# A change to a kernel

A Trainium2 kernel in raw Bass. Each change is traced through the code before it is run; then its result is given, and at the end why.

## The inputs

From the reference program:

~~~python
D_MODEL = 1024
BATCH = 1
SEQ = 512
DEPTH = 1
DEC_BATCH = 8
DEC_SEQ = 4
PAST_LEN = 4096
PAGE_SIZE = 128
RET_HEADS = 4
RET_DK = 128
RET_DV = 128
GLA_HEADS = 4
GLA_DK = 64
GLA_DV = 128
GLA_GATE_RANK = 16
GLA_GATE_TAU = 16.0
D_FF = 2816
CONV_WIDTH = 3
CHUNK = 64
ROPE_BASE = 10000.0
EPS = 1e-6
SPLIT_SIZES = (RET_HEADS * RET_DK, RET_HEADS * RET_DK, RET_HEADS * RET_DV, RET_HEADS * RET_DV,
               GLA_HEADS * GLA_DK, GLA_HEADS * GLA_DK, GLA_HEADS * GLA_DV, GLA_HEADS * GLA_DV,
               GLA_GATE_RANK, D_MODEL, D_MODEL)
D_IN = (2 * RET_HEADS * RET_DK + 2 * RET_HEADS * RET_DV + 2 * GLA_HEADS * GLA_DK
        + 2 * GLA_HEADS * GLA_DV + GLA_GATE_RANK + 2 * D_MODEL)
kernel_name = 'hybrid_retention_gla_convffn_step'
_drawn_inputs = setup_inputs
def setup_inputs(seed: int = 0) -> dict:
    key = jax.random.key(seed)
    ks = jax.random.split(key, 24)
    f32 = jnp.float32
    def nrm(k, shape, scale):
        return jax.random.normal(k, shape, f32) * scale
    def gain(k, shape):
        return 1.0 + 0.02 * jax.random.normal(k, shape, f32)
    return {
        'x_prompt': nrm(ks[0], (BATCH, SEQ, D_MODEL), 1.0),
        'x_sample': nrm(ks[1], (DEC_BATCH, DEC_SEQ, D_MODEL), 1.0),
        'state_ret': nrm(ks[2], (DEPTH, DEC_BATCH, RET_HEADS, RET_DK, RET_DV), 0.3),
        'state_gla': nrm(ks[3], (DEPTH, DEC_BATCH, GLA_HEADS, GLA_DK, GLA_DV), 0.3),
        'cache_conv': nrm(ks[4], (DEPTH, DEC_BATCH, CONV_WIDTH - 1, D_FF), 1.0),
        'ln1': gain(ks[5], (DEPTH, D_MODEL)),
        'w_in': nrm(ks[6], (DEPTH, D_MODEL, D_IN), D_MODEL ** -0.5),
        'w_gate_up': nrm(ks[7], (DEPTH, GLA_GATE_RANK, GLA_HEADS * GLA_DK), GLA_GATE_RANK ** -0.5),
        'b_gate_up': nrm(ks[8], (DEPTH, GLA_HEADS * GLA_DK), 0.1),
        'g_ret': gain(ks[9], (DEPTH, RET_HEADS * RET_DV)),
        'g_gla': gain(ks[10], (DEPTH, GLA_HEADS * GLA_DV)),
        'w_ret_out': nrm(ks[11], (DEPTH, RET_HEADS * RET_DV, D_MODEL), (RET_HEADS * RET_DV) ** -0.5),
        'w_gla_out': nrm(ks[12], (DEPTH, GLA_HEADS * GLA_DV, D_MODEL), (GLA_HEADS * GLA_DV) ** -0.5),
        'w_o': nrm(ks[13], (DEPTH, D_MODEL, D_MODEL), D_MODEL ** -0.5),
        'ln2': gain(ks[14], (DEPTH, D_MODEL)),
        'w_up': nrm(ks[15], (DEPTH, D_MODEL, 2 * D_FF), D_MODEL ** -0.5),
        'conv_w': nrm(ks[16], (DEPTH, CONV_WIDTH, D_FF), CONV_WIDTH ** -0.5),
        'conv_b': nrm(ks[17], (DEPTH, D_FF), 0.02),
        'w_down': nrm(ks[18], (DEPTH, D_FF, D_MODEL), D_FF ** -0.5),
        'ln_f': gain(ks[19], (D_MODEL,)),
    }
def setup_inputs(seed=0):
    import zlib
    import numpy as np
    out = dict(_drawn_inputs(seed))
    spreads = {}
    factors = {'g_ret': 8.0, 'g_gla': 8.0, 'ln2': 2.74, 'conv_b': 5.473, 'ln_f': 2.84}
    for name, (base, spread) in spreads.items():
        noise = np.random.default_rng([zlib.crc32(name.encode()), seed]).standard_normal(out[name].shape)
        drawn = base * np.exp(spread * noise) if base else spread * noise
        out[name] = __import__('jax').numpy.asarray(drawn.astype(out[name].dtype))
    for name, factor in factors.items():
        out[name] = (out[name] * factor).astype(out[name].dtype)
    return out
~~~

## The kernel

This version passes the check below. Parts that the changes do not touch are left out, as marked.

~~~python
from contextlib import ExitStack
import numpy as np
import concourse.bass as bass
from concourse import mybir
F32 = mybir.dt.float32
F32R = mybir.dt.float32r
U32 = mybir.dt.uint32
ALU = mybir.AluOpType
ACT = mybir.ActivationFunctionType
P = 128
D_MODEL, SEQ, DEC_BATCH, DEC_SEQ, PAST_LEN = 1024, 512, 8, 4, 4096
HEADS, RET_DK, DV, GLA_DK, RANK = 4, 128, 128, 64, 16
D_FF, CONV_WIDTH, CHUNK, EPS = 2816, 3, 64, 1e-6
NS = DEC_BATCH * DEC_SEQ
NT = SEQ + NS
HALF = NT // 2
NJ = SEQ // P
NC = SEQ // CHUNK
KD = D_MODEL // P
# ... lines 20 to 24 left out
MG = MR + D_MODEL
# ... lines 26 to 49 left out
def constants():
# ... lines 51 to 57 left out
    scale = RET_DK ** -0.5
# ... lines 59 to 63 left out
    for h in range(HEADS):
        c2[:NS, C2_DS + NS * h:C2_DS + NS * (h + 1)] = same * gamma[h] ** (s[None, :] - s[:, None]) * scale
        c2[:, C2_QD + NS * h:C2_QD + NS * (h + 1)] = gamma[h] ** (s % DEC_SEQ + 1)
        c2[:, C2_TL + h] = gamma[h] ** (P - 1 - j) * scale
        c2[:NS, C2_TLS + h] = gamma[h] ** (DEC_SEQ - 1 - s % DEC_SEQ) * scale
        gap = j[None, :] - j[:, None]
        decay[:, h, 0] = np.where(gap >= 0, gamma[h] ** np.maximum(gap, 0) * scale, 0.0)
# ... lines 71 to 82 left out
class Steps:
    def __init__(self, eng, sem):
        self.eng, self.sem, self.n, self.off = eng, sem, 0, 0
# ... lines 86 to 88 left out
    def wait(self):
        self.eng.wait_ge(self.sem, self.off + self.n)
def aux_uses():
    names = ["ln1", ("x", NJ)] + [("x", j) for j in range(NJ)]
    names += [s[0] if len(s) == 1 and s[0] in ("rstd1", "vec", "cache") else s for s in middle_order() if s[0] in PSUM_STEPS]
    names += ["rstd2"] + [("tail", i) for i in range(3)] + [("y", f) for f in range(MD)]
    names += [("ya", 0), ("ya", 1)] + [("yb", f) for f in range(MD, KD)]
    return {n: k for k, n in enumerate(names)}
PSUM_STEPS = ("rstd1", "vec", "cache", "v", "z", "zs", "b", "kt", "gs", "gt", "gu", "gx", "go", "gw", "gn", "rk", "rs", "ro", "rw", "rp", "rn")
def middle_order():
    after = {
        (1, 0): [("vec",)], (1, 1): [("cache",)], (2, 1): [("sc",)], (3, 1): [("la",), ("v", 0)],
        (4, 0): [("v", 1)], (4, 1): [("b", 0), ("v", 2), ("ex", 0), ("ws", 0), ("ws", 1)],
        (5, 0): [("v", 3)], (5, 1): [("kt", 0), ("ws", 2), ("gs", 0), ("rope", 0)],
        (6, 0): [("gu", 0), ("gt", 0), ("rope", 1)], (6, 1): [("go", 0), ("rope", 2)],
        (7, 0): [("b", 1), ("rope", 3)], (7, 1): [("ex", 1), ("rope", 4)],
# ... lines 105 to 130 left out
    for u in range(U_GATE):
        for j in ((1,) if HEAD_UNITS[u][0] == "ga" else (0, 1)):
# ... lines 133 to 139 left out
            if (u, j) == (1, 1):
                order.append(("rstd1",))
# ... lines 142 to 147 left out
def build(nc, A, O):
# ... lines 149 to 152 left out
    T = NT * 4
# ... lines 154 to 164 left out
    y_nat = at("y_nat", [P, NJ, D_MODEL], 0)
# ... lines 166 to 173 left out
    y_smp = at("y_smp", [NS, D_MODEL], a0 + 5 * AB)
    assert a0 + 5 * AB + D_MODEL * 4 + T <= a0 + 2 * KD * T
# ... lines 176 to 179 left out
    rstd = at("rstd", [P, NT], o)
# ... lines 181 to 186 left out
    VB = (NJ + 1) * HEADS * DV * 4
    vg = at("vg", [P, NJ, HEADS * DV], vg_o)
    vgs = at("vgs", [NS, HEADS * DV], vg_o + NJ * 2048)
    vr_o = vg_o + VB
    vr = at("vr", [P, NJ, HEADS * DV], vr_o)
    vrs = at("vrs", [NS, HEADS * DV], vr_o + NJ * 2048)
    C = vr_o + VB
    yhi = at("yhi", [P, 2 * HEADS, NT], C, F32R)
    ylo = at("ylo", [P, 2 * HEADS, NT], C + 8 * T, F32R)
    x_nat = at("x_nat", [P, NJ, D_MODEL], C)
    x_smp = at("x_smp", [NS, D_MODEL], C + NJ * D_MODEL * 4)
    cache = at("cache", [2 * DEC_BATCH, D_FF], C + (NJ + 1) * D_MODEL * 4)
# ... lines 199 to 201 left out
    gst = at("gst", [P, 2, NC, DV], g)
    az = at("az", [P, NJ, 256], g)
    azs = at("azs", [NS, 256], g + 4096); g += 8192
    s0g = at("s0g", [P, DEC_BATCH, DV], g); g += 4096
    ktn = at("ktn", [P, NJ, P], g); g += 2048
    kts = at("kts", [NS, P], g); g += 512
    gvm = at("gvm", [3 * NS, DEC_BATCH, DV], g, F32R); g += 4096
# ... lines 209 to 215 left out
    s0r = [at(f"s0r{i}", [P, DEC_BATCH, DV], o + i * 4096) for i in range(2)]
# ... lines 217 to 229 left out
    rsp = at("rsp", [P, NJ - 1, DV], o + NJ * P * 4)
# ... lines 231 to 236 left out
    grs2 = [grs, at("grs1", [P, NT], C + 11 * T)]
# ... lines 238 to 243 left out
    gv3 = at("gv3", [3 * NS, DV], o_sc + 2 * T, F32R)
# ... lines 245 to 248 left out
    rvm = at("rvm", [3 * NS, DEC_BATCH, DV], vg_o + 2560, F32R)
    rv3 = at("rv3", [3 * NS, DV], vg_o + 7424, F32R)
    assert 7424 + DV * 4 <= VB
    rqs = at("rqs", [P, NS], vg_o + 6656)
    rss = at("rss", [NS, NS], vg_o + 6784)
    rst = at("rst", [P, DV], vg_o + 6912)
# ... lines 255 to 296 left out
    osq = [at("osq0", [P, NT], f + 3 * T), at("osq1", [P, NT], a0 + 5 * AB + D_MODEL * 4)]
# ... lines 298 to 302 left out
    eps = c1[:, C1_EPS:C1_EPS + 1]
# ... lines 304 to 309 left out
    def halves(t):
        return t.rearrange("p (a b) -> p a b", a=2)
    def bank(name, b):
        return ax[:, 2 * (USE[name] % 2) + b, :]
    def bank2(name):
        k = 2 * (USE[name] % 2)
        return ax[:, k:k + 2, 0:HALF]
    def sem(name):
        return ctx.enter_context(nc.semaphore(name))
# ... lines 319 to 322 left out
    w0_in = [sem(f"w0_in{c}") for c in range(NJ)]
    landed = [sem(f"landed{s}") for s in range(2)]
    hi_ready, lo_ready = sem("hi_ready"), sem("lo_ready")
    hi0_part, lo0_part = sem("hi0_part"), sem("lo0_part")
    hi1_part = sem("hi1_part")
    filled = [sem(f"filled{j}") for j in range(2)]
    drained = [sem(f"drained{j}") for j in range(2)]
    aux_filled = [sem(f"aux_filled{j}") for j in range(2)]
    aux_drained = [sem(f"aux_drained{j}") for j in range(2)]
    part_done, part_added = sem("part_done"), sem("part_added")
    sum_begun = [sem(f"sum_begun{i}") for i in range(4)]
    sum_done = [sem(f"sum_done{i}") for i in range(4)]
    ring_in = [sem(f"ring_in{i}") for i in range(RING)]
    first2_in = sem("first2_in")
    b_hi, b_lo, t_ready = map(sem, ("b_hi", "b_lo", "t_ready"))
    finx_ready = sem("finx_ready")
    gap_clear = sem("gap_clear")
    act_step, dve_step, pool_step = sem("act_step"), sem("dve_step"), sem("pool_step")
    n_hi, n_lo = sem("n_hi"), sem("n_lo")
# ... lines 342 to 348 stand in the diff
    z_abs, ln_done, la_ready = sem("z_abs"), sem("ln_done"), sem("la_ready")
    b_gap, decays, qkd_ready = sem("b_gap"), sem("decays"), sem("qkd_ready")
    s0g_in, s0g_out, gst_out = map(sem, ("s0g_in", "s0g_out", "gst_out"))
    gvm_ready, rvm_ready = sem("gvm_ready"), sem("rvm_ready")
    qbs_ready = sem("qbs_ready")
    k3_high, k3_ready = sem("k3_high"), sem("k3_ready")
    osq_done, o_ready = sem("osq_done"), sem("o_ready")
    swapped, qk_ready = sem("swapped"), sem("qk_ready")
    dec_in = [sem(f"dec_in{i}") for i in range(2)]
    s0r_in = [sem(f"s0r_in{i}") for i in range(2)]
    s0r_out = [sem(f"s0r_out{i}") for i in range(2)]
    rst_out = sem("rst_out")
    rqd_ready = sem("rqd_ready")
    silu_done, y_prod, y_hi, y_lo = map(sem, ("silu_done", "y_prod", "y_hi", "y_lo"))
    vs_begun = [sem(f"vs_begun{i}") for i in range(4)]
    vs_done = [sem(f"vs_done{i}") for i in range(4)]
    gs_begun = [sem(f"gs_begun{i}") for i in range(4)]
    gs_done = [sem(f"gs_done{i}") for i in range(4)]
    ghi_part, glo_part = sem("ghi_part"), sem("glo_part")
# ... lines 368 to 370 left out
    ext_prev, ext_saved = sem("ext_prev"), sem("ext_saved")
    cb_first, conv_done, gelu_done, gl_scaled = map(sem, ("cb_first", "conv_done", "gelu_done", "gl_scaled"))
# ... lines 373 to 475 left out
    def aux_wait_drained(eng, name):
        k = USE[name]
        eng.wait_ge(aux_drained[k % 2], k // 2 + 1)
# ... lines 479 to 484 left out
    def drained_sem(name):
        return aux_drained[USE[name] % 2]
# ... lines 487 to 489 left out
    LAST_AUX = [n for n in USE if USE["rstd2"] - 2 <= USE[n] < USE["rstd2"]]
# ... lines 491 to 496 left out
    def vdst(h):
        big, small = (vg, vgs) if h < HEADS else (vr, vrs)
        c = (h % HEADS) * DV
        return big[:, :, c:c + DV], small[:, c:c + DV]
# ... lines 501 to 626 left out
    def _(pool):
        st = Steps(pool, pool_step)
        def values(v3, v, h, last_ready):
            x = v[:, h * DV:(h + 1) * DV]
            pool.wait_ge(*last_ready)
            st.did(pool.tensor_copy(v3[0:NS, :], x))
            st.wait()
            st.did(pool.tensor_copy(v3[2 * NS:3 * NS, :], x))
            st.wait()
            st.did(pool.tensor_tensor(v3[NS:2 * NS, :], x, v3[0:NS, :].bitcast(F32), ALU.subtract))
            st.wait()
        def spread(out, v3, ready):
            pool.tensor_tensor(out[:, :, :], v3[:, :].bitcast(F32).unsqueeze(1).to_broadcast([3 * NS, DEC_BATCH, DV]),
                               c2[0:3 * NS, C2_BM:C2_BM + DEC_BATCH].unsqueeze(2).to_broadcast([3 * NS, DEC_BATCH, DV]),
# ... lines 641 to 668 left out
        pool.wait_ge(rstd_ready, 1)
# ... lines 670 to 778 left out
        def up_pair(i):
# ... lines 780 to 789 left out
            for j in range(2):
                pool.wait_ge(gelu_done, i * 2 + j + 1)
                pool.tensor_tensor(gl[j][:, :], gl[j][:, :], rstd[:, :], ALU.mult).then_inc(gl_scaled, 1)
# ... lines 793 to 817 left out
        pool.wait_ge(rst_out, 64)
    @block.scalar
    def _(act):
        st = Steps(act, act_step)
        def run(out, in_, func, done, **kw):
            return act.activation(out, in_, func, **kw).then_inc(done, 1)
        def hi(u, s, landed_count, slot_free=None):
            act.wait_ge(landed[s], landed_count - (32 if s == 0 else 0))
            if slot_free is not None:
                act.wait_ge(*slot_free)
            c = RANK if u == U_GA else UC
            run(whi[s][:, :, 0:c], raw[s][:, :, 0:c], ACT.Copy, hi_ready)
        act.dma_start(lnrow[:, :], A["ln1"][0].rearrange("(r p) -> r p", p=P)).then_inc(ln1_in, 16)
        aux_wait_filled(act, "ln1")
        run(ln1[:, :], bank("ln1", 0)[:, 0:KD], ACT.Copy, drained_sem("ln1"))
        def square(f, places):
            n = squares[0]
            if n > 1:
                act.wait_ge(acc_done, n - 1)
# ... lines 837 to 845 stand in the diff
            run(whi[0][:, ks, :], raw[0][:, ks, :], ACT.Copy, hi0_part if c < NJ - 1 else hi_ready)
        norms = 0
        for s in ORDER:
            k = s[0]
            if s == ("split", 1):
                act.wait_ge(landed[1], 32)
                run(whi[1][:, 0:4, :], raw[1][:, 0:4, :], ACT.Copy, hi1_part)
                run(whi[1][:, 4:8, :], raw[1][:, 4:8, :], ACT.Copy, hi_ready)
            elif k == "split":
                u = s[1]
                hi(u, u % 2, 32 * (u // 2 + 1), (filled[1], fills(1, u - 2)) if u >= 2 else None)
            elif k == "n1":
                aux_wait_drained(act, "ln1")
                aux_wait_drained(act, ("x", NJ))
                first_high(0)
                for c in range(NJ):
                    f = 2 * c
                    aux_wait_filled(act, ("x", c))
                    run(resid[:, f, 0:SEQ], bank(("x", c), 0), ACT.Copy, x_kept)
                    act.wait_ge(x_kept, c + 1)
                    run(nhi[:, f, :], resid[:, f, :], ACT.Copy, n_hi, scale=ln1[:, f:f + 1])
                    aux_wait_drained(act, ("x", c))
                    run(nhi[:, f + 1, :], resid[:, f + 1, :], ACT.Copy, n_hi, scale=ln1[:, f + 1:f + 2])
                    if c < NJ - 1:
                        first_high(c + 1)
            elif k == "vec":
                aux_wait_filled(act, "vec")
                run(vecs[:, :], bank("vec", 0)[:, 0:NV], ACT.Copy, drained_sem("vec"))
            elif k == "cache":
                aux_wait_filled(act, "cache")
                run(pt[:, :, 2:18], bank("cache", 0)[:, 0:16 * KF].rearrange("p (f r) -> p f r", r=16), ACT.Copy,
                    drained_sem("cache"))
            elif k == "sq1":
                run(sq8[:, :, :], resid[:, :, :], ACT.Square, sq8_done)
            elif k == "mt" and s[1] < 2:
                _, u, j = s
# ... lines 882 to 888 stand in the diff
                st.did(act.activation(big, bank(s, 0).rearrange("p (j v) -> p j v", j=NJ), ACT.Copy))
                run(small, bank(s, 1)[0:NS, 0:P], ACT.Copy, drained_sem(s))
            elif k == "la":
                aux_wait_filled(act, ("z",))
                zb = 2 * (USE[("z",)] % 2)
                run(az[:, :, :].rearrange("p (b j) c -> p b (j c)", b=2), ax[:, zb:zb + 2, :], ACT.Abs, z_abs)
                aux_wait_filled(act, ("zs",))
                run(azs[:, :], bank(("zs",), 0)[0:NS, 0:256], ACT.Abs, z_abs)
                act.wait_ge(z_abs, 2)
                st.did(act.activation(az[:, :, :], az[:, :, :], ACT.Exp, scale=-1.0))
                st.did(act.activation(azs[:, :], azs[:, :], ACT.Exp, scale=-1.0))
                st.wait()
                run(az[:, :, :], az[:, :, :], ACT.Ln, ln_done, bias=1.0)
                run(azs[:, :], azs[:, :], ACT.Ln, ln_done, bias=1.0)
            elif k == "ex":
                p = s[1]
                aux_wait_filled(act, ("b", p))
                st.did(act.activation(bcum[:, 0:SEQ], bank(("b", p), 0), ACT.Copy))
                run(bcum[:, SEQ:NT], bank(("b", p), 1)[:, 0:NS], ACT.Copy, drained_sem(("b", p)))
# ... lines 908 to 911 left out
                st.did(act.activation(ebp[:, :], bcum[:, :], ACT.Exp))
                st.did(act.activation(ebm[:, :], bcum[:, :], ACT.Exp, scale=-1.0))
                act.wait_ge(b_gap, p + 1)
                run(etl[:, :], etl[:, :], ACT.Exp, decays)
            elif k == "kt":
# ... lines 917 to 923 left out
                run(kts[:, :], bank(s, 1)[0:NS, 0:P], ACT.Copy, drained_sem(s))
            elif k == "go":
                p = s[1]
                aux_wait_filled(act, s)
                st.did(act.activation(gla_out(2 * p)[:, 0:SEQ], bank(s, 0), ACT.Copy))
                run(gla_out(2 * p + 1)[:, 0:SEQ], bank(s, 1), ACT.Copy, drained_sem(s))
            elif k == "gy":
                s = ("gx", s[1])
                aux_wait_filled(act, s)
                act.wait_ge(qbs_ready, 2 * s[1] + 2)
                st.did(act.activation(gla_out(2 * s[1])[:, SEQ:NT], bank(s, 0)[:, 0:NS], ACT.Copy))
                run(gla_out(2 * s[1] + 1)[:, SEQ:NT], bank(s, 0)[:, NS:2 * NS], ACT.Copy, drained_sem(s))
            elif k in ("gsq", "rsq"):
                aux_wait_drained(act, ("go", s[1] // 2) if k == "gsq" else ("ro", s[1]))
                if k == "gsq":
                    aux_wait_drained(act, ("gx", s[1] // 2))
                n = NORMS.index(("gn" if k == "gsq" else "rn", s[1]))
                if n == 0:
                    act.wait_ge(qk_ready, 8)
                else:
                    aux_wait_filled(act, NORMS[n - 1])
                run(gsq[:, :], normed(NORMS[n]), ACT.Square, osq_done)
            elif k in ("gn", "rn"):
# ... lines 947 to 953 stand in the diff
                act.wait_ge(drained[i % 2], fills(i % 2, 5 + i // 2))
                if i > 0:
                    act.wait_ge(qk_ready, i)
                half = RET_DK // 2
                st.did(act.activation(swp[0:half, :], qk[half:P, i, :], ACT.Copy))
                run(swp[half:P, :], qk[0:half, i, :], ACT.Copy, swapped)
            elif k == "rx":
                s = ("ro", s[1])
                aux_wait_filled(act, s)
                st.did(act.activation(qk[:, s[1], 0:SEQ], bank(s, 0), ACT.Copy))
                run(qk[:, s[1], SEQ:NT], bank(s, 1)[:, 0:NS], ACT.Copy, drained_sem(s))
            elif k == "sl":
                n = s[1]
                u, j = 11 + n // 2, n % 2
                act.wait_ge(drained[j], fills(j, u))
                run(y_parts(n)[0][:, :], y_parts(n)[0][:, :], ACT.Silu, silu_done)
            elif k == "y2":
                n = s[1]
                if n == 0:
# ... lines 973 to 985 left out
        def sigmoid(g, j, sign):
            t = gsig[:, 2 * g + j, :]
            run(t, t, ACT.Sigmoid, gate_done, scale=sign)
# ... lines 989 to 991 left out
        def t_high(sums, highs, i):
# ... lines 993 to 995 left out
            for n, (t, count) in enumerate(highs[i]):
# ... lines 997 to 1001 left out
                for m, (out, in_) in enumerate(parts):
                    ins = act.activation(out, in_, ACT.Copy, scale=sign)
# ... lines 1004 to 1007 left out
        for k in range(4):
            run(tile(tsum[0], k), resid[:, k, HALVES[1]], ACT.Copy, t_first, scale=vec(V_LN1 + k))
# ... lines 1010 to 1046 left out
                        act.wait_ge(block_scaled, 4 * (q - 1) + j + 1)
                        sigmoid(0, j, 1.0 - 2 * j)
                keep(v_kept[:, :], (ax, mm)[g], blocks(g, q)[1], 1)
                if blocks(g, q)[1]:
                    act.wait_ge(block_added, 4 * blocks(g, q)[1])
                keep(u_kept[:, :], (ax, mm)[g], blocks(g, q)[1], 2)
                next_hi(u)
            else:
                next_hi(u)
                for j in range(2) if g else ():
                    act.wait_ge(block_scaled, 4 * (q - 1) + 3 + j)
                    sigmoid(1, j, 1.0 - 2 * j)
        for n in range(4):
            u = U_WO + n
            for j in range(2):
                f = 2 * n + j
                act.wait_ge(drained[j], FW[j] + n + 1)
                run(nhi[:, f, :], resid[:, f, :], ACT.Copy, n_hi, scale=vec(V_LN2 + f))
                square(f, hsq)
                if f == 4:
# ... lines 1067 to 1073 stand in the diff
                t = i * 2 + j
                if j == 1 and i in UP_BLOCKS:
                    keep(gact[:, 2 * i, HALVES[0]], ax, b, 0)
                act.wait_ge(drained[j], up_fills(j, i) + 1)
                act.wait_ge(ext_prev, t + 1)
                if j == 1:
                    act.wait_ge(gelu_done, t)
                run(cb[:, 0:CONV], ext[:, 0:CONV], ACT.Identity, cb_first, scale=vec(V_CW + t), bias=vec(V_CB + t))
                if j == 1:
                    next_hi(x)
                if j == 1 and i in UP_BLOCKS:
                    keep(gact[:, 2 * i + 1, HALVES[1]], ax, b, 1)
                act.wait_ge(conv_done, t + 2)
                if i > 0:
                    act.wait_ge(*gact_made(j, i - 1))
                st.did(act.activation(gl[j][:, 0:SEQ], cb[:, 0:SEQ], ACT.Gelu))
                run(gl[j][:, SEQ:NT].rearrange("p (b t) -> p b t", t=DEC_SEQ), conv_seqs, ACT.Gelu, gelu_done)
                if i == 0 and j == 1:
                    t_high(usum, uhigh, 0)
                    t_high(usum, uhigh, 1)
# ... lines 1094 to 1103 left out
        def tail_rows(i):
# ... lines 1105 to 1107 left out
            run(tail_nat[32 * i:32 * i + 18, 0:P * n], ax[0:18, b:b + 2, :].rearrange("p a b -> p (a b)")[:, 0:P * n],
                ACT.Copy, drained_sem(("tail", i)))
# ... lines 1110 to 1127 left out
        def turned(name, rows, smp=None):
            aux_wait_filled(act, name)
            if smp is None:
                run(*rows, ACT.Copy, drained_sem(name))
            else:
                st.did(act.activation(*rows, ACT.Copy))
                run(*smp, ACT.Copy, drained_sem(name))
# ... lines 1135 to 1140 left out
        for u in range(PARTS):
# ... lines 1142 to 1152 left out
            if 20 <= u < 24:
# ... lines 1154 to 1157 left out
                run(fin[f % 2][:, :], resid[:, f, :], ACT.Copy, fin_ready, scale=vec(V_LNF + f))
# ... lines 1159 to 1163 left out
            if u == 24:
                st.did(act.activation(rstd_col[:, NJ + 1:NJ + 2], eps, ACT.Sqrt))
            if u == 25:
                for f in (4, 5):
                    aux_wait_filled(act, ("y", f - 2))
                    run(fin[f % 2][:, 2 * P:NT], resid[:, f, 2 * P:NT], ACT.Copy, finb_ready, scale=vec(V_LNF + f))
# ... lines 1170 to 1174 left out
                run(rstd_col[:, 0:2], mm[:, 0, 0:2], ACT.Sqrt, last_roots, scale=1.0 / D_MODEL, bias=eps)
            if u == 26:
                y_rows(4)
                run(fin[0][:, 2 * P:NT], resid[:, 6, 2 * P:NT], ACT.Copy, finb_ready, scale=vec(V_LNF + 6))
# ... lines 1179 to 1182 left out
        run(fin[1][:, 2 * P:NT], resid[:, 7, 2 * P:NT], ACT.Copy, finb_ready, scale=vec(V_LNF + 7))
        y_rows(6)
        act.wait_ge(last_sums, 2)
        run(rstd_col[:, 2:4], mm[:, 1, 2:4], ACT.Sqrt, last_roots, scale=1.0 / D_MODEL, bias=eps)
        run(rstd_col[0:NS, NJ:NJ + 1], mm[0:NS, 1, NJ:NJ + 1], ACT.Sqrt, last_roots, scale=1.0 / D_MODEL, bias=eps[0:NS])
        y_rows(7)
        act.wait_ge(last_rstd, 2)
        aux_wait_drained(act, ("yb", 6))
        aux_wait_drained(act, ("yb", 7))
        j = NJ - 1
        run(y_nat[:, j, :], y_nat[:, j, :], ACT.Copy, y_done_a, scale=rstd_col[:, j:j + 1])
        act.wait_ge(y_done_a, 1)
        act.dma_start(O[0][0].rearrange("(j p) d -> p j d", p=P)[:, j, :], y_nat[:, j, :]).then_inc(y_out_a, 16)
        act.wait_ge(y_out_a, 16)
    @block.vector
    def _(dve):
        st = Steps(dve, dve_step)
        def lo(u, s, count):
            dve.wait_ge(hi_ready, count)
            if u == U_GA:
                dve.tensor_tensor(whi[s][:, :, RANK:2 * RANK], raw[s][:, :, 0:RANK], whi[s][:, :, 0:RANK].bitcast(F32),
                                  ALU.subtract).then_inc(lo_ready, 1)
                return
            dve.tensor_tensor(wlo[s][:, :, :], raw[s][:, :, :], whi[s][:, :, :].bitcast(F32), ALU.subtract
                              ).then_inc(lo_ready, 1)
# ... lines 1208 to 1216 stand in the diff
            dve.wait_ge(sq_done, n + 1)
            if first:
                dve.tensor_copy(out[:, :], places[n % 2][:, :]).then_inc(acc_done, 1)
            else:
                dve.wait_ge(acc_done, n)
                dve.tensor_tensor(out[:, :], out[:, :], places[n % 2][:, :], ALU.add).then_inc(acc_done, 1)
            adds[0] += 1
        dve.memset(zeros[:, :], 0.0).then_inc(zeros_ready, 1)
        aux_wait_filled(dve, ("x", NJ))
        dve.tensor_copy(resid[:, :, SEQ:NT], bank(("x", NJ), 0)[:, 0:KD * NS].rearrange("p (f t) -> p f t", f=KD)
                        ).then_inc(drained_sem(("x", NJ)), 1)
        def first_low(c):
            ks = slice(2 * c, 2 * c + 2)
            dve.wait_ge(*((hi0_part, c + 1) if c < NJ - 1 else (hi_ready, 1)))
            dve.tensor_tensor(wlo[0][:, ks, :], raw[0][:, ks, :], whi[0][:, ks, :].bitcast(F32), ALU.subtract
                              ).then_inc(lo0_part if c < NJ - 1 else lo_ready, 1)
        norms = 0
        for s in ORDER:
            k = s[0]
# ... lines 1236 to 1243 left out
            elif k == "n1":
# ... lines 1245 to 1247 left out
                for c in range(NJ):
                    f = 2 * c
                    aux_wait_filled(dve, ("x", c))
                    dve.tensor_copy(resid[:, f + 1, 0:SEQ], bank(("x", c), 1)).then_inc(drained_sem(("x", c)), 1)
                    dve.wait_ge(n_hi, f + 1)
                    dve.scalar_tensor_tensor(nlo[:, f, :], resid[:, f, :], ln1[:, f:f + 1], nhi[:, f, :].bitcast(F32),
                                             op0=ALU.mult, op1=ALU.subtract).then_inc(n_lo, 1)
                    dve.wait_ge(n_hi, f + 2)
                    dve.scalar_tensor_tensor(nlo[:, f + 1, :], resid[:, f + 1, :], ln1[:, f + 1:f + 2],
                                             nhi[:, f + 1, :].bitcast(F32), op0=ALU.mult, op1=ALU.subtract
                                             ).then_inc(n_lo, 1)
                    if c < NJ - 1:
                        first_low(c + 1)
                dve.wait_ge(x_kept, NJ)
                aux_wait_drained(dve, ("x", NJ - 1))
            elif k == "sq1":
                dve.wait_ge(sq8_done, 1)
                st.did(dve.tensor_tensor(sq8[:, 0:4, :], sq8[:, 0:4, :], sq8[:, 4:8, :], ALU.add))
                st.wait()
                st.did(dve.tensor_tensor(sq8[:, 0:2, :], sq8[:, 0:2, :], sq8[:, 2:4, :], ALU.add))
# ... lines 1268 to 1274 stand in the diff
                    dve.wait_ge(drained[j], fills(j, 1))
                st.did(dve.tensor_tensor(gqk[:, :, :], gqk[:, :, :], rstd[:, :].unsqueeze(1).to_broadcast([P, 4, NT]),
                                         ALU.mult))
            elif k == "mt" and s[1] >= 2:
                _, u, j = s
                kind, n = HEAD_UNITS[u][0], fills(j, u)
                if kind == "ga":
                    dve.wait_ge(ones_row, 1)
                    dve.wait_ge(filled[1], n)
                    dve.tensor_tensor(halves(ga[0:2 * RANK, :]), slot(1)[0:2 * RANK], halves(rstd[0:2 * RANK, :]), ALU.mult
                                      ).then_inc(drained[1], 1)
                elif kind in ("gv", "rv"):
                    h = 2 * (u - 3) + j if kind == "gv" else HEADS + 2 * (u - 9) + j
                    if h >= 2:
                        aux_wait_filled(dve, ("v", h - 2))
                    scaled(vst[h % 2][:, :], j, n)
                elif kind in ("gg", "rg"):
                    y = 2 * (u - 11) + j
                    if y == 0:
# ... lines 1294 to 1300 left out
            elif k == "la":
                dve.wait_ge(z_abs, 2)
                zb = 2 * (USE[("z",)] % 2)
                dve.tensor_scalar(la[:, :, :].rearrange("p (b j) c -> p b (j c)", b=2), ax[:, zb:zb + 2, :], 0.0, None,
                                  ALU.min).then_inc(drained_sem(("z",)), 1)
                dve.tensor_scalar(las[:, :], bank(("zs",), 0)[0:NS, 0:256], 0.0, None, ALU.min
                                  ).then_inc(drained_sem(("zs",)), 1)
# ... lines 1308 to 1312 left out
            elif k == "ex":
# ... lines 1314 to 1326 left out
                st.wait()
# ... lines 1328 to 1338 left out
            elif k == "gs":
# ... lines 1340 to 1346 left out
                dve.copy_predicated(gsc[1][:, :, :], causal, bank(s, 1).rearrange("p (j i) -> p j i", j=NJ)
                                    ).then_inc(drained_sem(s), 1)
            elif k == "gt":
# ... lines 1350 to 1354 left out
                dve.copy_predicated(gss[1][:, :], causal, bank(s, 1)[0:NS, 0:NS]).then_inc(drained_sem(s), 1)
            elif k == "gu":
                p = s[1]
                aux_wait_filled(dve, s)
                for c in range(NC):
                    new = bank(s, c % 2)[:, (c // 2) * DV:(c // 2 + 1) * DV]
# ... lines 1361 to 1363 left out
                    st.wait()
                    last = CHUNK * (c + 1) - 1
                    ins = dve.scalar_tensor_tensor(gst[:, p, c, :], gst[:, p, c - 1, :], ebp[:, last:last + 1], new,
                                                   op0=ALU.mult, op1=ALU.add)
                    if c < NC - 1:
                        st.did(ins)
                    else:
                        ins.then_inc(drained_sem(s), 1)
            elif k == "gw":
                h = s[1]
                r = slice(GLA_DK * (h % 2), GLA_DK * (h % 2) + GLA_DK)
                aux_wait_filled(dve, s)
                end = ebp[r, SEQ + DEC_SEQ - 1:NT:DEC_SEQ].unsqueeze(2).to_broadcast([GLA_DK, DEC_BATCH, DV])
                st.did(dve.tensor_tensor(s0g[r, :, :], s0g[r, :, :], end, ALU.mult))
                st.wait()
                b = 2 * (USE[s] % 2)
                dve.tensor_tensor(s0g[r, :, :].rearrange("p (a b) v -> p a (b v)", a=2), ax[r, b:b + 2, :],
                                  s0g[r, :, :].rearrange("p (a b) v -> p a (b v)", a=2), ALU.add
                                  ).then_inc(drained_sem(s), 1)
# ... lines 1383 to 1391 stand in the diff
                                         op0=ALU.mult, op1=ALU.mult).then_inc(o_ready, 1)
            elif k == "rope":
                i = s[1]
                if i == 0:
                    dve.wait_ge(rope_in, 32)
                dve.wait_ge(swapped, i + 1)
                dve.wait_ge(drained[i % 2], fills(i % 2, 5 + i // 2))
                st.did(dve.tensor_tensor(rsn[:, :], swp[:, :], sinT[:, :], ALU.mult))
                st.did(dve.tensor_tensor(qk[:, i, :], qk[:, i, :], cosT[:, :], ALU.mult))
                st.wait()
                dve.tensor_tensor(qk[:, i, :], qk[:, i, :], rsn[:, :], ALU.add).then_inc(qk_ready, 1)
            elif k == "rk":
                h = s[1]
                aux_wait_filled(dve, s)
                aux_wait_filled(dve, ("rp", h - 1) if h else ("gw", 3))
                st.did(dve.tensor_scalar(rkn[:, :, :], bank(s, 0).rearrange("p (j c) -> p j c", j=NJ),
                                         c2[:, C2_TL + h:C2_TL + h + 1], None, ALU.mult))
                tail = c2[0:NS, C2_TLS + h:C2_TLS + h + 1]
                st.did(dve.tensor_scalar(k3[0:NS, :], bank(s, 1)[0:NS, 0:P], tail, None, ALU.mult))
                dve.tensor_scalar(k3[NS:2 * NS, :], bank(s, 1)[0:NS, 0:P], tail, None, ALU.mult).then_inc(k3_high, 1)
                dve.tensor_scalar(rks[:, :], bank(s, 1)[0:NS, 0:P], tail, None, ALU.mult).then_inc(drained_sem(s), 1)
            elif k == "rs":
# ... lines 1414 to 1420 left out
                dve.tensor_tensor(rss[:, :], bank(s, 1)[0:NS, 0:NS], c2[0:NS, C2_DS + NS * h:C2_DS + NS * (h + 1)],
                                  ALU.mult).then_inc(drained_sem(s), 1)
            elif k == "rp":
# ... lines 1424 to 1426 left out
                st.did(dve.tensor_copy(rsp[:, 0, :], bank(s, 0)[:, 0:DV]))
                for j in range(1, NJ):
                    st.wait()
                    if j == NJ - 1 and h > 0:
                        dve.wait_ge(rst_out, 16 * h)
                    ins = dve.scalar_tensor_tensor(rsp[:, j, :] if j < NJ - 1 else rst[:, :], rsp[:, j - 1, :], gamma(h, P),
                                                   bank(s, 0)[:, DV * j:DV * (j + 1)], op0=ALU.mult, op1=ALU.add)
                    if j < NJ - 1:
                        st.did(ins)
                    else:
                        ins.then_inc(drained_sem(s), 1)
            elif k == "rw":
# ... lines 1439 to 1442 left out
                dve.scalar_tensor_tensor(t, t, gamma(h, DEC_SEQ), ax[:, b:b + 2, :], op0=ALU.mult, op1=ALU.add
                                         ).then_inc(drained_sem(s), 1)
# ... lines 1445 to 1465 left out
        def make_sums(sums, gain, k):
# ... lines 1467 to 1471 left out
            st.wait()
            st.did(dve.scalar_tensor_tensor(a, x0, lx, a, op0=ALU.mult, op1=ALU.subtract))
            st.did(dve.scalar_tensor_tensor(b, x0, lx, c, op0=ALU.mult, op1=ALU.add))
            st.wait()
# ... lines 1476 to 1495 left out
        for n, (kind, g, q) in enumerate(GATES):
# ... lines 1497 to 1512 left out
            elif kind == "out":
                for j in range(2):
                    m = 2 * q + j
                    for b in range(2):
# ... lines 1517 to 1522 left out
                        dve.tensor_tensor(halves(mx[b][:, :]), slot(b), halves(gsig[:, 2 * b + j, :]), ALU.mult
# ... lines 1524 to 1534 left out
            elif kind == "four":
# ... lines 1536 to 1538 left out
                st.wait()
# ... lines 1540 to 1544 left out
            else:
# ... lines 1546 to 1550 left out
                dve.tensor_tensor(out[0][:, HALVES[0]], block(g, 2), m_kept[:, :], ALU.add).then_inc(block_added, 1)
                dve.wait_ge(block_added, 4 * b + 3)
                dve.tensor_tensor(out[0], out[0], rstd[:, :], ALU.mult).then_inc(block_scaled, 1)
                dve.wait_ge(block_done, p + 7)
                dve.tensor_tensor(out[1][:, HALVES[0]], block(g, 3), u_kept[:, :], ALU.add).then_inc(block_added, 1)
                dve.wait_ge(block_added, 4 * b + 4)
                dve.tensor_tensor(out[1], out[1], rstd[:, :], ALU.mult).then_inc(block_scaled, 1)
                dve.wait_ge(block_scaled, 2 * b + 2)
                next_lo(u)
        for n in range(4):
            u = U_WO + n
            for j in range(2):
                f = 2 * n + j
                dve.wait_ge(filled[j], FW[j] + n + 1)
                dve.tensor_tensor(halves(resid[:, f, :]), slot(j), halves(resid[:, f, :]), ALU.add).then_inc(drained[j], 1)
                dve.wait_ge(n_hi, KD + f + 1)
                dve.wait_ge(drained[j], FW[j] + n + 1)
                dve.scalar_tensor_tensor(nlo[:, f, :], resid[:, f, :], vec(V_LN2 + f), nhi[:, f, :].bitcast(F32),
                                         op0=ALU.mult, op1=ALU.subtract).then_inc(n_lo, 1)
                add_square(acc, hsq, f == 0)
# ... lines 1571 to 1577 stand in the diff
            dve.wait_ge(s0r_out[i], 32)
        def third(low, up):
            dve.tensor_tensor(low, up, low, ALU.subtract).then_inc(t_ready, 1)
        def up_pair(i):
            x, blocked, b = up_unit(i), i in UP_BLOCKS, up_block(i)
            out = gact[:, 2 * i, :], gact[:, 2 * i + 1, :]
            for j in range(2):
                t = i * 2 + j
                dve.wait_ge(conv_done, t + 1)
                dve.wait_ge(ext_prev, t + 1)
                dve.wait_ge(filled[j], up_fills(j, i) + 1)
                st.did(dve.tensor_tensor(ext[:, 2:2 + HALF], mm[:, 2 * j, 0:HALF], rstd[:, 0:HALF], ALU.mult))
                st.did(dve.tensor_tensor(ext[:, 2 + HALF:2 + SEQ], mm[:, 2 * j + 1, 0:SEQ - HALF], rstd[:, HALF:SEQ],
                                         ALU.mult))
                dve.tensor_tensor(seqs[:, :, 2:2 + DEC_SEQ],
                                  mm[:, 2 * j + 1, SEQ - HALF:HALF].rearrange("p (b t) -> p b t", t=DEC_SEQ),
                                  rstd[:, SEQ:NT].rearrange("p (b t) -> p b t", t=DEC_SEQ), ALU.mult
                                  ).then_inc(drained[j], 1)
                dve.wait_ge(drained[j], up_fills(j, i) + 1)
                dve.wait_ge(cb_first, t + 1)
                st.did(dve.scalar_tensor_tensor(cb[:, 0:CONV], ext[:, 1:1 + CONV], vec(V_CW + KF + t),
                                                cb[:, 0:CONV], op0=ALU.mult, op1=ALU.add))
                st.wait()
# ... lines 1601 to 1605 left out
            if blocked:
                dve.wait_ge(block_kept, 3 * b + 3)
                st.did(dve.tensor_tensor(out[1][:, HALVES[1]], out[1][:, HALVES[1]], u_sum[:, :], ALU.add))
                st.wait()
# ... lines 1610 to 1616 left out
            for j in range(2):
                t = i * 2 + j
                dve.wait_ge(gl_scaled, t + 1)
                if not blocked:
                    dve.wait_ge(filled[j], up_fills(j, i) + 2)
                    dve.tensor_tensor(halves(out[j]), slot(j), halves(gl[j][:, :]), ALU.mult).then_inc(drained[j], 1)
# ... lines 1623 to 1654 left out
        def add_part(u):
# ... lines 1656 to 1667 left out
            elif p in (2, 3):
                if p == 3:
                    st.did(dve.tensor_tensor(r1[:, h0], b, r1[:, h0], ALU.add))
                ins = dve.tensor_tensor(halves(r2), halves(r2), b.unsqueeze(1).to_broadcast([P, 2, HALF]), ALU.subtract)
# ... lines 1672 to 1706 left out
        def factors(e):
            dve.wait_ge(last_roots, 1 if e == 0 else 3)
            ins = dve.reciprocal(rstd_col[:, 2 * e:2 * e + 2], rstd_col[:, 2 * e:2 * e + 2])
            if e == 0:
                ins.then_inc(last_rstd, 1)
            else:
                st.did(ins)
                dve.reciprocal(rstd_col[0:NS, NJ:NJ + 1], rstd_col[0:NS, NJ:NJ + 1]).then_inc(last_rstd, 1)
# ... lines 1715 to 1746 left out
    def _(pe):
# ... lines 1748 to 1767 left out
        def small(out, w, x, start=True, stop=True, done=None):
            ins = pe.matmul(out, w, x, start=start, stop=stop, skip_group_check=True)
            if done is not None:
                ins.then_inc(done, 1)
        def turn(out, in_, done=None):
            ins = pe.transpose(out, in_, ident[0:in_.shape[0], 0:in_.shape[0]])
            if done is not None:
                ins.then_inc(done, 1)
# ... lines 1776 to 1780 left out
        def summed(name, sq):
            aux_take(pe, name)
            for a in range(2):
                small(bank(name, a)[:, 0:HALF], ones, sq[:, HALF * a:HALF * (a + 1)],
                      done=filled_sem(name) if a else None)
# ... lines 1786 to 1836 left out
        for s in ORDER:
# ... lines 1838 to 1864 left out
            elif k == "rstd1":
                pe.wait_ge(acc1_done, 1)
                summed("rstd1", acc)
# ... lines 1868 to 1872 left out
            elif k in ("za", "z"):
# ... lines 1874 to 1878 left out
                for j in range(2) if k == "za" else range(2, NJ):
                    small(bank(s, j // 2)[:, 256 * (j % 2):256 * (j % 2 + 1)], ga[:, P * j:P * (j + 1)],
                          wg[:, :], done=filled_sem(s) if j == NJ - 1 else None)
            elif k == "zs":
                aux_take(pe, s)
                small(bank(s, 0)[0:NS, 0:256], ga[:, SEQ:NT], wg[:, :], done=filled_sem(s))
            elif k == "b":
# ... lines 1886 to 1891 left out
                small(bank(s, 1)[:, 0:NS], las[:, P * p:P * (p + 1)], c2[0:NS, C2_U4:C2_U4 + NS], done=filled_sem(s))
# ... lines 1893 to 1895 left out
            elif k == "gs":
# ... lines 1897 to 1899 left out
                for j in range(NJ):
                    c = slice(P * j, P * (j + 1))
                    for i, r in enumerate(PAIR):
                        small(bank(s, i)[:, c], ebm[r, c], gqk[r, p, c], done=filled_sem(s) if i and j == NJ - 1 else None)
            elif k == "gt":
# ... lines 1905 to 1907 left out
                for i, r in enumerate(PAIR):
                    small(bank(s, i)[0:NS, 0:NS], ebm[r, SEQ:NT], gqk[r, p, SEQ:NT], done=filled_sem(s) if i else None)
            elif k == "gu":
# ... lines 1911 to 1915 left out
                for h in (2 * p, 2 * p + 1):
                    o = slice(GLA_DK * (h % 2), GLA_DK * (h % 2) + GLA_DK)
                    for c in range(NC):
                        t = slice(CHUNK * (c % 2), CHUNK * (c % 2) + CHUNK)
                        small(bank(s, c % 2)[o, DV * (c // 2):DV * (c // 2 + 1)], ktn[t, c // 2, o],
                              vg[t, c // 2, DV * h:DV * (h + 1)],
                              done=filled_sem(s) if h % 2 and c == NC - 1 else None)
            elif k == "go":
# ... lines 1924 to 1927 left out
                for i in range(2):
                    h = 2 * p + i
                    for j in range(NJ):
                        small(bank(s, i)[:, P * j:P * (j + 1)], vg[:, j, DV * h:DV * (h + 1)], gsc[i][:, j, :], start=j == 0,
                              stop=False)
                for c in range(1, NC):
                    t = slice(CHUNK * c, CHUNK * (c + 1))
                    for i, r in enumerate(PAIR):
                        small(bank(s, i)[:, t], gst[r, p, c - 1, :], gqk[r, p, t], start=False, stop=True,
                              done=filled_sem(s) if i and c == NC - 1 else None)
            elif k in ("gx", "gy"):
                p = s[1]
                s = ("gx", p)
                if k == "gx":
# ... lines 1942 to 1945 left out
                    for i in range(2):
                        h = 2 * p + i
                        small(bank(s, 0)[:, NS * i:NS * (i + 1)], vgs[:, DV * h:DV * (h + 1)], gss[i][:, :], start=i == 0,
                              stop=False)
                out = bank(s, 0)[:, 0:2 * NS].rearrange("p (h t) -> p h t", h=2)
                for b in range(4) if k == "gx" else range(4, DEC_BATCH):
                    t = slice(DEC_SEQ * b, DEC_SEQ * (b + 1))
                    small(out[:, :, t], s0g[:, b, :], qbs[:, :, t], start=False, stop=b == DEC_BATCH - 1,
                          done=filled_sem(s) if b == DEC_BATCH - 1 else None)
            elif k in ("gw", "rw"):
# ... lines 1956 to 1965 left out
                for a in range(2):
                    small(bank(s, a), k3[:, :], vm[:, 4 * a:4 * (a + 1), :].rearrange("s b v -> s (b v)"),
                          done=filled_sem(s) if a else None)
# ... lines 1969 to 1974 left out
            elif k == "rs":
# ... lines 1976 to 1980 left out
                small(bank(s, 1)[0:NS, 0:NS], qk[:, HEADS + h, SEQ:NT], qk[:, h, SEQ:NT], done=filled_sem(s))
            elif k == "rp":
# ... lines 1983 to 1986 left out
                for j in range(NJ):
                    small(bank(s, 0)[:, DV * j:DV * (j + 1)], rkn[:, j, :], vr[:, j, DV * h:DV * (h + 1)],
                          done=filled_sem(s) if j == NJ - 1 else None)
            elif k == "ro":
# ... lines 1991 to 1993 left out
                for j in range(NJ):
                    small(bank(s, 0)[:, P * j:P * (j + 1)], vr[:, j, DV * h:DV * (h + 1)], rsc[:, j, :], start=j == 0,
                          stop=j == 0)
                pe.wait_ge(s0r_in[h % 2], 16 * (h // 2 + 1))
                small(bank(s, 1)[:, 0:NS], vrs[:, DV * h:DV * (h + 1)], rss[:, :], stop=False)
                sample_states(h, range(4))
            elif k == "rx":
# ... lines 2001 to 2005 left out
                for j in range(1, NJ):
                    small(bank(s, 0)[:, P * j:P * (j + 1)], rsp[:, j - 1, :], rqd[:, j - 1, :], start=False,
                          done=filled_sem(s) if j == NJ - 1 else None)
# ... lines 2009 to 2087 left out
        def up_first(kx):
            pe.wait_ge(n_lo, KD + kx + 1)
            if kx == KD - 1:
                pe.wait_ge(acc_done, KD)
                summed("rstd2", acc)
        for n, (kind, i) in enumerate(UPS):
# ... lines 2094 to 2106 left out
            elif kind == "four":
                if i == 1:
                    aux_wait_drained(pe, "rstd2")
# ... lines 2110 to 2154 left out
        def sums(e, sq, start, stop):
            for j in (2 * e, 2 * e + 1):
                small(mm[:, e, j:j + 1], sq[:, P * j:P * (j + 1)], ones[:, 0:1], start=start and j == 2 * e, stop=stop,
                      done=last_sums if e == 0 and j == 1 else None)
            if e == 1:
                small(mm[0:NS, e, NJ:NJ + 1], sq[:, SEQ:NT], ones[:, 0:1], start=False, stop=stop,
                      done=last_sums if stop else None)
# ... lines 2162 to 2197 left out
OUTPUTS = [(1, SEQ, D_MODEL), (DEC_BATCH, DEC_SEQ, D_MODEL), (1, 1, HEADS, RET_DK, DV), (1, DEC_BATCH, HEADS, RET_DK, DV),
           (1, 1, HEADS, GLA_DK, DV), (1, DEC_BATCH, HEADS, GLA_DK, DV), (1, 1, CONV_WIDTH - 1, D_FF),
# ... lines 2200 to 2213 left out
~~~

## The check

Each version is built for the chip and then run in the instruction-level simulator with its race detector on. The run must end, and the outputs must be finite and agree with the reference within bounds. A version can fail by a data race, a semaphore race, a deadlock, NaN or inf, wrong values, a read of memory that it has not written, or a refusal by the build. The simulator fills memory that was never written with NaN and refuses most reads of bytes that still belong to an earlier tile.

## Change 1, to the kernel above

~~~diff
--- before.py
+++ after.py
@@ -342,7 +342,7 @@
     x_kept = sem("x_kept")
     sq8_done, acc1_done = sem("sq8_done"), sem("acc1_done")
     sq_done, acc_done = sem("sq_done"), sem("acc_done")
-    rstd_ready = sem("rstd_ready")
+    rstd_ready, root_ready = sem("rstd_ready"), sem("root_ready")
     last_sq, last_sums, last_roots, last_rstd = map(sem, ("last_sq", "last_sums", "last_roots", "last_rstd"))
     finb_ready = sem("finb_ready")
     ones_row, masks_clear = sem("ones_row"), sem("masks_clear")
@@ -837,9 +837,11 @@
             run(places[n % 2][:, :], resid[:, f, :], ACT.Square, sq_done)
             squares[0] += 1
         squares = [0]
-        def root(name, width):
+        def inverse_root(name, width):
             aux_wait_filled(act, name)
-            run(halves(rstd[:, :]), bank2(name), ACT.Sqrt, drained_sem(name), scale=1.0 / width, bias=eps)
+            run(halves(rstd[:, :]), bank2(name), ACT.Ln, drained_sem(name), scale=1.0 / width, bias=eps)
+            aux_wait_drained(act, name)
+            run(rstd[:, :], rstd[:, :], ACT.Exp, rstd_ready, scale=-0.5)
         def first_high(c):
             ks = slice(2 * c, 2 * c + 2)
             act.wait_ge(w0_in[c], 16)
@@ -882,7 +884,7 @@
                 act.wait_ge(filled[j], fills(j, u))
                 run(halves(gqk[:, 2 * u + j, :]), slot(j), ACT.Copy, drained[j])
             elif k == "rstd1":
-                root("rstd1", D_MODEL)
+                inverse_root("rstd1", D_MODEL)
             elif k == "v":
                 aux_wait_filled(act, s)
                 big, small = vdst(s[1])
@@ -947,7 +949,9 @@
                 aux_wait_filled(act, s)
                 if norms > 1:
                     act.wait_ge(o_ready, norms - 1)
-                run(halves(grs2[norms % 2][:, :]), bank2(s), ACT.Sqrt, drained_sem(s), scale=1.0 / DV, bias=eps)
+                run(halves(grs2[norms % 2][:, :]), bank2(s), ACT.Ln, drained_sem(s), scale=1.0 / DV, bias=eps)
+                aux_wait_drained(act, s)
+                run(grs2[norms % 2][:, :], grs2[norms % 2][:, :], ACT.Exp, root_ready, scale=-0.5)
                 norms += 1
             elif k == "rope":
                 i = s[1]
@@ -1067,7 +1071,7 @@
                     for k in range(4):
                         run(tile(usum[0], k), resid[:, k, HALVES[1]], ACT.Copy, t_first, scale=vec(V_LN2 + k))
             hi(u + 2, u % 2, 32 * (u // 2 + 2), (filled[1], FW[1] + n + 1))
-        root("rstd2", D_MODEL)
+        inverse_root("rstd2", D_MODEL)
         for i in range(KF // 2):
             x, b = up_unit(i), up_block(i)
             for j in range(2):
@@ -1208,9 +1212,6 @@
         def scaled(out, j, count):
             dve.wait_ge(filled[j], count)
             dve.tensor_tensor(halves(out), slot(j), halves(rstd[:, :]), ALU.mult).then_inc(drained[j], 1)
-        def inverse(out, name, done):
-            aux_wait_drained(dve, name)
-            dve.reciprocal(out, out).then_inc(done, 1)
         adds = [0]
         def add_square(out, places, first):
             n = adds[0]
@@ -1268,7 +1269,6 @@
                 st.wait()
                 dve.tensor_tensor(acc[:, :], sq8[:, 0, :], sq8[:, 1, :], ALU.add).then_inc(acc1_done, 1)
             elif k == "rstd1":
-                inverse(rstd[:, :], "rstd1", rstd_ready)
                 dve.wait_ge(rstd_ready, 1)
             elif k == "sc":
                 for j in range(2):
@@ -1383,9 +1383,7 @@
             elif k in ("gi", "ri"):
                 s = ("gn" if k == "gi" else "rn", s[1])
                 root = grs2[norms % 2]
-                inverse(root[:, :], s, dve_step)
-                st.n += 1
-                st.wait()
+                dve.wait_ge(root_ready, norms + 1)
                 h = s[1]
                 norms += 1
                 dve.scalar_tensor_tensor(normed(s), normed(s), vec((V_GGLA if k == "gi" else V_GRET) + h), root[:, :],
@@ -1571,7 +1569,7 @@
                 if f >= 5:
                     make_sums(usum, V_LN2, f - 5)
             lo(u + 2, u % 2, u + 3)
-        inverse(rstd[:, :], "rstd2", rstd_ready)
+        aux_wait_drained(dve, "rstd2")
         dve.memset(ext[:, 0:2], 0.0).then_inc(conv_done, 1)
         dve.wait_ge(rstd_ready, 2)
         for i in range(2):
~~~

### Trace

1. Hunks in the diff's order.
- Semaphores: `root_ready` is added beside `rstd_ready`.
- Scalar helper: `root` becomes `inverse_root`. It runs Ln from `bank2(name)` into `rstd`, waits on the drained semaphore, then runs Exp in place on `rstd` with scale -0.5, incrementing `rstd_ready`.
- Scalar `rstd1`: calls the new helper.
- Scalar `gn`/`rn`: Ln from `bank2(s)` into `grs2[norms % 2]`, a wait on drained, then Exp in place, incrementing `root_ready`.
- Scalar before the up units: `inverse_root("rstd2", D_MODEL)`.
- Vector: `inverse` is removed.
- Vector `rstd1`: the reciprocal is removed and the wait on `rstd_ready` 1 stays.
- Vector `gi`/`ri`: the reciprocal, `st.n += 1` and `st.wait()` are replaced by `dve.wait_ge(root_ready, norms + 1)`.
- Vector `rstd2`: the reciprocal becomes a bare `aux_wait_drained(dve, "rstd2")`.

2. Arithmetic. The old result is 1/sqrt(s/width + eps). The new one is exp(-0.5 * ln(s/width + eps)), the same function. Scale and bias apply before the function, so Ln sees s/width + eps. The sums come from squares multiplied by `ones`, so they are not negative, and eps keeps the argument above zero: neither NaN nor -inf arises. The Exp passes no bias, like the existing `run(etl[:, :], etl[:, :], ACT.Exp, decays)`. The Trainium skill's page "ScalarE: Activation LUTs" gives exp a few hundred ulp at most, about 2e-5 relative. It gives no ulp figure for Ln. An absolute error d in the logarithm becomes d/2 relative in the factor. With mean squares of ordinary size the logarithm stays within a few units, so nothing is amplified.

3. Operands. Ln reads PSUM through `bank2`, shaped [P, 2, HALF] with HALF = 272, and writes `halves(rstd)` of the same shape. Only the function differs from the Sqrt that stood there. Exp reads and writes fp32 SBUF [P, 544]. `eps` is a [P, 1] column, taken as a pointer bias as before. Both functions are already used in this kernel, so no new table set has to exist.

4. Is the in-place Exp ordered after Ln? The Scalar engine issues both, and its order alone is not trusted for a read after a write. Ln increments `drained_sem(name)`, which is `aux_drained[k % 2]`. `aux_wait_drained(act, name)` waits for `k // 2 + 1` on that semaphore. Could k//2 + 1 be reached without Ln? The count holds one drain per use of a parity. The wait needs the (k//2 + 1)th drain, and Ln is that one for use k, with earlier uses supplying k//2. A drain of use k+2 follows its fill, and that fill takes the pair only after drain k. The lines of `aux_take` are left out. The removed Vector helper made this same wait before reading the same bytes, so the value is the one that names Ln's completion.

5. The other side: does the wait stall the Scalar queue for ever? Ln precedes it on the same queue and needs only `aux_wait_filled`, which was there before. Nothing from Vector has to arrive in between, so no cycle forms.

6. `rstd_ready` counts. Scalar increments it once at `rstd1`, giving 1, and once at `rstd2`, giving 2. The Vector increments came from two `inverse` calls, both gone. The waits are 1 on Vector, 1 on Pool (`pool.wait_ge(rstd_ready, 1)`) and 2 on Vector before the up pairs. The totals match, and all increments come from one engine.

7. Does the second write of `rstd` meet late readers of the first? Sqrt wrote `rstd` at this same point of the Scalar queue before. Ln now holds that place and Exp comes later, after the same fill. The fill follows `acc_done` reaching KD, which comes after the gate work that multiplied by `rstd` on Vector. A reader that was safe against Sqrt is safe against Ln and Exp.

8. Readers of the second value. Vector waits `rstd_ready` 2 before `ext` is computed from `rstd`. Pool multiplies by `rstd` after `gelu_done`, whose Gelu follows `conv_done` increments that Vector issues past that wait. Both therefore come after Exp. For the first value, `scaled` and the `gqk` multiply sit behind the `rstd1` entry, where Vector waits for 1.

9. `gn`/`gi` by hand, eight norms. Scalar norm 0 runs Ln and Exp on `grs2[0]`, giving `root_ready` 1. Vector waits for 0 + 1, and the line stands before `norms += 1`. Norm 1 uses `grs2[1]` and count 2. Norm 2 on Scalar waits `o_ready` >= 1, so Vector's read of `grs2[0]` for norm 0 is complete before Ln overwrites it. Norm 4 waits for 3, covering norm 2. Norm 7 waits for 6, covering norm 5, the previous user of buffer 1; Vector then waits for 8. One increment per norm, each on its own trip.

10. What did the removed `aux_wait_drained(dve, s)` and `st.wait()` also cover? `normed(s)` is written by Scalar copies (`gla_out`, or `qk` at `rx`) and read by Scalar's Square. Square feeds PE through `osq_done`, PE fills the bank, Scalar waits for the fill, and Exp comes after. So `root_ready` orders both behind Vector's in-place multiply. Earlier Vector writes to `qk[:, i, :]` end in `qk_ready`, and Scalar's later overwrites of those bytes stand behind products of them. That chain reaches Vector too.

11. Did a later Vector operation lean on `st.wait()` inside `gi`? In the printed bodies, `gu`, `gw`, `rope` and `rp` each wait for themselves between a write and its read, and the `rk` results go to other engines. The heads of `rs`, `rw`, `gs` and `gt` are left out, so a hidden dependence there cannot be excluded. The counter stays consistent: the old increment of `dve_step` and its `st.n += 1` leave together, so later `st.wait()` values remain reachable.

12. Vector at `rstd2`. `aux_wait_drained(dve, "rstd2")` keeps the point after which `ext[:, 0:2]` is cleared. Before, the clear also followed the reciprocal's issue, but that touched only `rstd`. Nothing about `ext` is loosened.

13. PSUM. The bank pair is released by Ln's increment, at completion of its read. Exp touches SBUF only, so PE refilling the pair cannot collide with it.

14. Names and counts. No printed line still calls `root(` or `inverse(`. The local `root = grs2[norms % 2]` on Vector remains defined and used. One semaphore is added; some lines of the lists are left out.

15. Weighing. No printed line gives a fault. The riskiest new access is the Exp that reads `grs2[norms % 2]` in place right behind Ln, closed by `aux_wait_drained(act, s)`. What remains is a dependence on the dropped Vector step wait in unseen lines, and the accuracy of Ln. The forecast is a pass.

Verdict before the run: it passes the check (chance of passing: 88 in 100).

### Result

The version passed the check. It also gave the right result on a Trainium2 chip.

## Why change 1 passed

A near version failed with a data race:

~~~text
RaceCondition: Single-core race (core 0)
WRITE(ext_176) without proper synchronization with prior op READ(acc_106) which is PE instruction #3300, but this WRITE is only synchronized with PE instructions through #3256.
Prior Instruction I-7428 :  PE Matmult out=[dt.float32@ax_set+1536:[[2048, 128], [1, 272]]] in=[dt.float32@acc_106_set+272:[[544, 128], [1, 272]], dt.float32@c1_66_set+128:[[264, 128], [1, 128]]] start_tensor_calc=True stop_tensor_calc=True tile_size=(128, 128) tile_position=(0, 0)  update:S[aux_filled1]++1
[cut]
~~~

From that version to this one:

~~~diff
--- before.py
+++ after.py
@@ -1570,4 +1570,5 @@
                     make_sums(usum, V_LN2, f - 5)
             lo(u + 2, u % 2, u + 3)
+        aux_wait_drained(dve, "rstd2")
         dve.memset(ext[:, 0:2], 0.0).then_inc(conv_done, 1)
         dve.wait_ge(rstd_ready, 2)
~~~

The easiest place to break was the wait before Vector's clear of the first two `ext` columns. `summed("rstd2", acc)` makes PE read `acc`. The address lines of `acc` and `ext` are left out, but the near version's message shows that they share bytes: WRITE(ext_176) against READ(acc_106) by PE #3300. That matmul reads `acc` from element 272, the second half, and increments `aux_filled1`.

The removed `inverse(rstd[:, :], "rstd2", rstd_ready)` contained `aux_wait_drained(dve, name)`. The reciprocal could go; this wait also protected `acc`. The passing version keeps it as `aux_wait_drained(dve, "rstd2")` directly before `dve.memset(ext[:, 0:2], 0.0)`. The chain is PE's last `summed` matmul, `aux_wait_filled(act, name)`, the Ln that increments `drained_sem(name)`, then Vector's wait.

The near version differs by that one line. There the reported write was synchronized only through PE #3256. The following `dve.wait_ge(rstd_ready, 2)` comes after the memset and its `conv_done` increment and cannot order what waits only for that increment.

The deciding rule, from the message and the skill's account of independent engines, is that an overwrite must be ordered after another engine's read. The run on the chip also gave the right result.

The trace in hindsight. The forecast was right. Steps 4 and 9 close the new in-place Exp and the `root_ready` counts; both recount correctly. Step 12 quotes the decisive wait but never says that it orders the writes of `ext` that follow the clear's `conv_done` increment after PE's read of `acc`, so the real risk was not closed by reason.

Step 5 is false in "needs only `aux_wait_filled`": in the `gn`/`rn` branch, when `norms > 1`, Ln also follows `act.wait_ge(o_ready, norms - 1)`. That wait was there before and precedes Ln. Step 10 states its order the wrong way round in "orders both behind Vector's in-place multiply": `root_ready` puts Vector's multiply behind the Scalar copies and Square.

Step 4 leaned on the left-out `aux_take`, and step 11 on left-out branch heads. The pass settles the doubts about the dropped Vector step wait and Ln's accuracy for this check's inputs.

To carry over. When a helper holding both a wait and a computation is removed because another engine now computes the value, list every later write that the wait ordered, on the old engine and on engines that wait for its later increments. Include writes to buffers the helper never named, which may share bytes with one another engine is still reading.
